# A change to a kernel

A Trainium2 kernel in raw Bass for eight cores. Each change is traced through the code before it is run; then its result is given, and at the end why.

## The inputs

From the reference program:

~~~python
D_MODEL = 1024
BATCH = 8
SEQ = 2048
DEPTH = 1
DEC_BATCH = 32
DEC_SEQ = 16
S5_GROUP = 16
S5_GROUPS = 32
S5_WIDTH = S5_GROUP * S5_GROUPS
S5_STATE = 64
LRU_WIDTH = D_MODEL
LRU_HEADS = 16
LRU_HEAD_DIM = LRU_WIDTH // LRU_HEADS
LRU_C = 8.0
CONV_W = 4
IN_COLS = 2 * S5_WIDTH + 2 * LRU_WIDTH + 2 * D_MODEL
EPS = 1e-6
DT_MIN = 1e-3
DT_MAX = 1e-1
def setup_inputs(seed: int = 0) -> dict:
    key = jax.random.key(seed)
    ks = jax.random.split(key, 32)
    f = jnp.float32
    nrm = lambda k, s, sc: sc * jax.random.normal(k, s, f)
    x_prompt = nrm(ks[0], (BATCH, SEQ, D_MODEL), 1.0)
    x_sample = nrm(ks[1], (DEC_BATCH, DEC_SEQ, D_MODEL), 1.0)
    state_s5 = nrm(ks[2], (DEPTH, DEC_BATCH, S5_GROUPS, S5_STATE, 2), 0.3)
    state_lru = nrm(ks[3], (DEPTH, DEC_BATCH, LRU_WIDTH), 0.5)
    state_conv = nrm(ks[4], (DEPTH, DEC_BATCH, CONV_W - 1, LRU_WIDTH), 1.0)
    ln_gain = 1.0 + nrm(ks[5], (DEPTH, D_MODEL), 0.05)
    w_in = nrm(ks[6], (DEPTH, D_MODEL, IN_COLS), D_MODEL ** -0.5)
    s5_lambda_re = -0.5 * jnp.exp(nrm(ks[7], (DEPTH, S5_GROUPS, S5_STATE), 0.05))
    s5_lambda_im = (math.pi * jnp.arange(S5_STATE, dtype=f)[None, None, :]
                    + nrm(ks[8], (DEPTH, S5_GROUPS, S5_STATE), 0.02))
    s5_log_dt = jax.random.uniform(ks[9], (DEPTH, S5_GROUPS), f,
                                   math.log(DT_MIN), math.log(DT_MAX))
    s5_b_re = nrm(ks[10], (DEPTH, S5_GROUPS, S5_STATE, S5_GROUP), (2.0 * S5_GROUP) ** -0.5)
    s5_b_im = nrm(ks[11], (DEPTH, S5_GROUPS, S5_STATE, S5_GROUP), (2.0 * S5_GROUP) ** -0.5)
    s5_c_re = nrm(ks[12], (DEPTH, S5_GROUPS, S5_GROUP, S5_STATE), S5_STATE ** -0.5)
    s5_c_im = nrm(ks[13], (DEPTH, S5_GROUPS, S5_GROUP, S5_STATE), S5_STATE ** -0.5)
    s5_d = nrm(ks[14], (DEPTH, S5_GROUPS, S5_GROUP), 1.0)
    w_glu = nrm(ks[15], (DEPTH, S5_WIDTH, S5_WIDTH), S5_WIDTH ** -0.5)
    b_glu = nrm(ks[16], (DEPTH, S5_WIDTH), 0.01)
    conv_w = nrm(ks[17], (DEPTH, CONV_W, LRU_WIDTH), CONV_W ** -0.5)
    conv_b = nrm(ks[18], (DEPTH, LRU_WIDTH), 0.01)
    lru_wa = nrm(ks[19], (DEPTH, LRU_HEADS, LRU_HEAD_DIM, LRU_HEAD_DIM), LRU_HEAD_DIM ** -0.5)
    lru_ba = nrm(ks[20], (DEPTH, LRU_HEADS, LRU_HEAD_DIM), 0.01)
    lru_wx = nrm(ks[21], (DEPTH, LRU_HEADS, LRU_HEAD_DIM, LRU_HEAD_DIM), LRU_HEAD_DIM ** -0.5)
    lru_bx = nrm(ks[22], (DEPTH, LRU_HEADS, LRU_HEAD_DIM), 0.01)
    a_c = jax.random.uniform(ks[23], (DEPTH, LRU_WIDTH), f, 0.9, 0.999)
    a_base = a_c ** (1.0 / LRU_C)
    lru_lambda = jnp.log(a_base) - jnp.log1p(-a_base)
    w_pa = nrm(ks[24], (DEPTH, S5_WIDTH, D_MODEL), S5_WIDTH ** -0.5)
    w_pb = nrm(ks[25], (DEPTH, LRU_WIDTH, D_MODEL), LRU_WIDTH ** -0.5)
    w_out = nrm(ks[26], (DEPTH, D_MODEL, D_MODEL), D_MODEL ** -0.5)
    final_gain = 1.0 + nrm(ks[27], (D_MODEL,), 0.05)
    return {'x_prompt': x_prompt, 'x_sample': x_sample, 'state_s5': state_s5,
            'state_lru': state_lru, 'state_conv': state_conv, 'ln_gain': ln_gain,
            'w_in': w_in, 's5_lambda_re': s5_lambda_re, 's5_lambda_im': s5_lambda_im,
            's5_log_dt': s5_log_dt, 's5_b_re': s5_b_re, 's5_b_im': s5_b_im,
            's5_c_re': s5_c_re, 's5_c_im': s5_c_im, 's5_d': s5_d, 'w_glu': w_glu,
            'b_glu': b_glu, 'conv_w': conv_w, 'conv_b': conv_b, 'lru_wa': lru_wa,
            'lru_ba': lru_ba, 'lru_wx': lru_wx, 'lru_bx': lru_bx, 'lru_lambda': lru_lambda,
            'w_pa': w_pa, 'w_pb': w_pb, 'w_out': w_out, 'final_gain': final_gain}
~~~

## The kernel

This version passes the check below. Parts that the changes do not touch are left out, as marked.

~~~python
import numpy as np
import concourse.bass as bass
import concourse.mybir as mybir
from concourse.bass_utils import run_bass_kernel_spmd
F32 = mybir.dt.float32
BF16 = mybir.dt.bfloat16
I32 = mybir.dt.int32
AF = mybir.ActivationFunctionType
ALU = mybir.AluOpType
NCORES = 8
D = 1024
NTOK = 2048 + 64
NT, HB, NU = 704, 352, 3
NC = NT // 8
NPC = 80
NBLK, NPAIR = 17, 9
RING, AHEAD = 8, 6
NXR = 12
PAD, GB = 4, 358
NG = 2 * NT + 2 * GB
NCP = NC
TWO_PI = float(2 * np.pi)
KZ, KC, K1, K8, NK = 0, 8, 8, 15, 16
FV_CW, FV_CB, FV_BA, FV_BX, FV_LAM, FV_BG, FV_LNG, NFV = 0, 32, 40, 48, 56, 64, 68, 76
class Arena:
    def __init__(self, ap, off=0):
        self.ap = ap
        self.off = off
    def take(self, shape, dt=F32):
        n = int(np.prod(shape[1:]))
        words = (n + 1) // 2 if dt == BF16 else n
        assert self.off + words <= self.ap.shape[1], (self.off, words, self.ap.shape)
        v = self.ap[:, self.off:self.off + words]
        self.off += words
        if dt != F32:
            v = v.bitcast(dt)
        if len(shape) == 3:
            v = v.rearrange("p (a b) -> p a b", b=shape[2])
        elif len(shape) == 4:
            v = v.rearrange("p (a b c) -> p a b c", b=shape[2], c=shape[3])
        return v
class Chain:
    def __init__(self, eng, sem):
        self.eng, self.sem, self.n, self.prior = eng, sem, 0, None
    def ready(self):
        if self.prior is not None:
            self.eng.wait_ge(*self.prior)
        return self.eng
    def put(self, ins, sem=None):
        if sem is None:
            self.n += 1
            ins.then_inc(self.sem, 1)
            self.prior = (self.sem, self.n)
        else:
            ins.then_inc(sem, 1)
            self.prior = (sem, 1)
def plan():
    for p in range(3):
        yield "norm", p, 0
    yield "ua", 0, 0
    yield "ua", 1, 0
    yield "norm", 3, 1
    yield "ua", 2, 0
    yield "ua", 3, 0
    yield "shin", 0, 0
    yield "za", 0, 0
    yield "za", 1, 0
    yield "norm", 4, 1
    yield "za", 2, 0
    yield "za", 3, 0
    yield "norm", 5, 1
    for i in range(4):
        yield "ua", i, 1
    yield "shin", 0, 1
    yield "norm", 6, 2
    yield "norm", 7, 2
    for q in range(4):
        yield "bct", q, 0
    yield "kv", 0, 0
    yield "z", 0, 0
    for q in range(4):
        yield "toep", q, 0
    yield "norm", 8, 2
    for i in range(4):
        yield "za", i, 1
    yield "z", 1, 0
    for i in range(4):
        yield "ua", i, 2
    yield "shin", 0, 2
    yield "y", 0, 0
    for i in range(4):
        yield "za", i, 2
    yield "z", 0, 1
    yield "y", 1, 0
    yield "shout", 0, 0
    yield from zbs(0, 6)
    yield "z", 1, 1
    yield "y", 0, 1
    yield from zbs(6, 10)
    yield "glu", 0, 0
    yield "z", 0, 2
    yield "y", 1, 1
    yield "shout", 0, 1
    yield from zbs(10, 15)
    yield "z", 1, 2
    yield "y", 0, 2
    yield from zbs(15, 20)
    yield "glu", 0, 1
    yield "y", 1, 2
    yield "shout", 0, 2
    yield from zbs(20, 24)
    for j in range(9):
        if j < 8:
            yield "ub", j, 0
        if j > 0:
            yield "gate", j - 1, 2
            yield "exp", j - 1, 0
        if j < 8:
            yield "ub", j, 1
        if j > 0:
            yield "ga", j - 1, 0
            yield "sqrt", j - 1, 0
        if j == 1:
            yield "glu", 0, 2
        if j < 8:
            yield "gate", j, 0
            yield "ub", j, 2
            yield "cast", j, 1
        if j > 0:
            yield "ga", j - 1, 1
        if j < 8:
            yield "gate", j, 1
        yield "rec", j, 0
        if j > 0:
            yield "decay", j - 1, 0
            yield "ga", j - 1, 2
    for c in range(8):
        for u in range(NU):
            if (c, u) == (7, 2):
                for b in range(4):
                    yield "out", b, 0
            yield "merge", c, u
    for b in range(4, NBLK):
        yield "out", b, 0
def zbs(a, b):
    for n in range(a, b):
        yield "zb", n // 3, n % 3
FRONT = ("norm", "ua", "za", "zb", "ub", "merge", "out")
COLS = {"ua": 0, "za": 4, "ub": 8, "zb": 16, "ga": 24, "gb": 32, "pa": 40, "pb": 48}
def tables():
    front, side, ring = {}, {}, []
    nf = ns = 0
    for stage, k, u in plan():
        if stage in FRONT:
            front[stage, k, u] = nf
            nf += 1
        names = {"merge": ["gb", "pa", "pb"]}.get(stage, [stage])
        for name in names:
            if name in COLS and (name, k) not in ring:
                ring.append((name, k))
        parts = {"bct": 1, "kv": 1, "toep": 1, "z": 2, "y": 2, "glu": 4, "gate": 2, "ga": 1, "merge": 2}.get(stage, 0)
        for q in range(parts):
            side[stage, k, u, q] = ns
            ns += 1
    return front, side, ring
def build_program():
    nc = bass.Bass("TRN2", target_bir_lowering=False)
    def din(name, shape, dt=F32):
        return nc.dram_tensor(name, list(shape), dt, kind="ExternalInput").ap()
    def dout(name, shape, dt=F32):
        return nc.dram_tensor(name, list(shape), dt, kind="ExternalOutput").ap()
    def dmid(name, shape, dt):
        return nc.dram_tensor(name, list(shape), dt, kind="Internal").ap()
    def sb(name, shape, dt=F32):
        return nc.alloc_sbuf_tensor(name, list(shape), dt).ap()
    def sem(name):
        return nc.alloc_semaphore(name)
    x_all = din("x_all", [NTOK, D])
    w_in_h = din("w_in_h", [40, 128, 1024])
    w_glu_h = din("w_glu_h", [128, 4, 512])
    w_pa_h = din("w_pa_h", [8, 128, 512])
    w_pb_h = din("w_pb_h", [8, 128, 1024])
    w_out_h = din("w_out_h", [128, 8, 1024])
    wa_h = din("wa_h", [128, 8, 128])
    wx_h = din("wx_h", [128, 8, 128])
    fvec_h = din("fvec_h", [128, NFV])
    ln_h = din("ln_h", [128, D])
    fg_h = din("fg_h", [128, D])
    s5prm_h = din("s5prm_h", [128, 3, 16])
    s5b_h = din("s5b_h", [128, 2, 16, 16])
    s5c_h = din("s5c_h", [128, 2, 16, 16])
    dmask_h = din("dmask_h", [128, 512])
    ident_h = din("ident_h", [128, 128])
    kvec_h = din("kvec_h", [128, NK])
    cvec_h = din("cvec_h", [128, NC])
    st_h_h = din("st_h_h", [128, 8, 5])
    st_halo_h = din("st_halo_h", [128, 8, 5, 3])
    st_s5_h = din("st_s5_h", [128, 2, 16, 5])
    y_all = dout("y_all", [NTOK, D])
    o_h = dout("o_h", [128, 8, 5])
    o_halo = dout("o_halo", [128, 8, 5, 3])
    o_s5 = dout("o_s5", [128, 2, 16, 5])
    d_u = [dmid(f"d_u{u}", [128, 8, 4 * NC], BF16) for u in range(NU)]
    d_y = [dmid(f"d_y{u}", [128, 8, 4 * NC], BF16) for u in range(NU)]
    hT = sb("hT", [128, 8, PAD + NTOK], BF16)
    ybz_w = sb("ybz_w", [128, 8448])
    gz_w = sb("gz_w", [128, 4224])
    ring = [sb(f"ring{i}", [128, 1024], BF16) for i in range(RING)]
    wab_w = sb("wab_w", [128, 1024])
    glu_w = sb("glu_w", [128, 1024])
    fvec = sb("fvec", [128, NFV])
    ident = sb("ident", [128, 128])
    identp = sb("identp", [128, 240], BF16)
    clam = sb("clam", [128, 8])
    hv = sb("hv", [128, 32])
    R8 = sb("R8", [128, 16])
    hst = sb("hst", [128, 8, 5])
    halo = sb("halo", [128, 8, 5, 3])
    s5st = sb("s5st", [128, 2, 16, 5])
    statA = sb("statA", [128, 4, 4])
    statB = sb("statB", [128, NXR, 4])
    small = sb("small", [128, 364])
    R = sb("R", [128, 24512])
    slot = [nc.alloc_psum_tensor(f"slot{i}", [128, 1024], F32).ap() for i in range(4)]
    szb = ybz_w.bitcast(BF16).rearrange("p (j t) -> p j t", j=8)
    sza = gz_w.bitcast(BF16).rearrange("p (j t) -> p j t", j=4)
    wa_bd = wab_w[:, 0:512].bitcast(BF16).rearrange("p (a b) -> p a b", b=128)
    wx_bd = wab_w[:, 512:1024].bitcast(BF16).rearrange("p (a b) -> p a b", b=128)
    w_glu = glu_w.bitcast(BF16).rearrange("p (a b) -> p a b", b=512)
    A = Arena(R)
    ua = [A.take([128, 8, 4, NC], BF16) for _ in range(NU)]
    U8 = [A.take([128, 8, 4, NC], BF16) for _ in range(NU)]
    U8 = [U8[2], U8[0], U8[1]]
    T_off = A.off
    ZR, ZI, WR, WI, S1, S2 = (A.take([128, 8, NC]) for _ in range(6))
    Sp = [[A.take([128, 8, NC], BF16) for _ in range(2)] for _ in range(2)]
    T_end = A.off
    CC, CS, R8T = (A.take([128, 16, NC]) for _ in range(3))
    K_off = A.off
    Toep = A.take([128, 32, 128], BF16)
    BcT = A.take([128, 16, 2, 128], BF16)
    Cc2 = A.take([128, 16, 2, 128], BF16)
    sga = [R[:, off:off + 1056].bitcast(BF16) for off in [4224 + 1056 * k for k in range(4)] + [1056 * k for k in range(4)]]
    A = Arena(R, T_off)
    xc, rb, ig = ([A.take([128, NG]) for _ in range(2)] for _ in range(3))
    a2 = A.take([128, NG])
    xcb = [A.take([128, 2 * GB], BF16) for _ in range(2)]
    A = Arena(R, T_off)
    mT = A.take([128, 8, NTOK], BF16)
    ma = [A.take([128, NT]) for _ in range(2)]
    mb = [A.take([128, NT]) for _ in range(2)]
    sgb = [A.take([128, NT], BF16) for _ in range(2)]
    xr = [A.take([128, D]) for _ in range(3)]
    fg = A.take([128, D])
    xr += [glu_w, wab_w] + [R[:, 1056 * k:1056 * k + D] for k in range(3)] + [gz_w[:, D * k:D * k + D] for k in range(4)]
    w_out = R[:, 4224:4224 + 4096].bitcast(BF16).rearrange("p (a b) -> p a b", b=1024)
    junkB = ybz_w[:, 0:512].bitcast(BF16)
    xt = [R[:, 2816 + 1024 * i:2816 + 1024 * i + 1024] for i in range(4)]
    ln = wab_w
    b2 = glu_w[:, 0:512].rearrange("p (r a b) -> p r a b", r=2, b=16)
    c2 = glu_w[:, 512:1024].rearrange("p (r a b) -> p r a b", r=2, b=16)
    A = Arena(ybz_w, 4224)
    xsb = [A.take([128, D], BF16) for _ in range(4)]
    TA, TB = (A.take([128, 8, 8, 16]) for _ in range(2))
    Kv = TA.rearrange("p a b c -> p (a b c)")[:, 0:256].bitcast(BF16)
    A = Arena(R[:, T_off:T_end])
    Gz = [A.take([128, 16, 8, 16]) for _ in range(2)]
    PWre, PWim = (A.take([128, 16, NK]) for _ in range(2))
    Bre, Bim = (A.take([128, 16, 16]) for _ in range(2))
    dmask = A.take([128, 512])
    A = Arena(R[:, K_off:])
    KA, KG, MAG = (A.take([128, 16, NK]) for _ in range(3))
    pNI = A.take([128, 16, NK], I32)
    pNF, pHS, PC, PS_, FRK = (A.take([128, 16, NK]) for _ in range(5))
    tb = A.take([128, 16, 16])
    CHT = A.take([128, 16, NC])
    cNI, FRC, cHS = CS.bitcast(I32), CC, CC
    A = Arena(small)
    prm = A.take([128, 3, 16])
    kvec = A.take([128, NK])
    cvec = A.take([128, NC])
    dt_, are, angt, nr, t1, t2, den, cre, cim, FRK8 = (A.take([128, 16]) for _ in range(10))
    yv, av, xv, zv, z2, pv = (A.take([128, 8]) for _ in range(6))
    lam_re, lam_im, logdt = prm[:, 0, :], prm[:, 1, :], prm[:, 2, :]
    ncim = sb("ncim", [128, 16, 16])
    tmpR, tmpI = small[:, 0:40].rearrange("p (a b) -> p a b", b=5), small[:, 40:80].rearrange("p (a b) -> p a b", b=5)
    front, side, wl = tables()
    place = {key: n for n, key in enumerate(wl)}
    def bc_last(ap2, n):
        return ap2.unsqueeze(2).broadcast_to([128, ap2.shape[1], n])
    def bc_mid(ap2, n):
        return ap2.unsqueeze(1).broadcast_to([128, n, ap2.shape[1]])
    def grp(ap4, two, gi):
        return ap4[two * 64:two * 64 + 64, gi, :, :].rearrange("p a b -> p (a b)")
    def rows_of(b):
        return min(128, NTOK - 128 * b), 128 * b
    def fs(key):
        return slot[front[key] % 2]
    def ss(key):
        return slot[2 + side[key] % 2]
    def halves(ps):
        return ps.rearrange("p (b x) -> p b x", b=2)[:, :, 0:HB]
    def two(ap):
        return ap.rearrange("p (b x) -> p b x", b=2)
    def unit(ap, u):
        return ap[:, NT * u:NT * u + NT]
    def wide(u):
        return HB if u < 2 else GB
    def tap_in(key, u, w):
        return fs(key).rearrange("p (b x) -> p b x", b=2)[:, :, 1 + w:1 + w + wide(u)]
    def sample_v(key):
        return fs(key)[:, 798:874].rearrange("p (s l) -> p s l", l=19)
    def part(ap, u):
        return ap[:, NT * u:NT * u + 2 * wide(u)]
    def gaps(ap):
        return ap[:, 2048:NG].rearrange("p (s l) -> p s l", l=19)
    def gated(key, u):
        return ss(key).rearrange("p (b x) -> p b x", b=2)[:, :, 0:wide(u)]
# ... lines 319 to 328 left out
    s_wd = [sem(f"wd{i}") for i in range(RING)]
    s_ua, s_za, s_zb, s_ga = (sem(n) for n in ("uad", "zad", "zbd", "gad"))
    s_du = [sem(f"du{u}") for u in range(NU)]
    s_u8 = [sem(f"u8{u}") for u in range(NU)]
# ... lines 333 to 343 left out
    for stage, k, u in plan():
# ... lines 345 to 351 left out
        elif stage == "zb":
            fdone.append((s_zb, n + 1))
        elif stage == "ub":
            fdone.append((s_cv, 3 * n + 3))
# ... lines 356 to 370 left out
        elif stage == "y":
            sdone += [(s_ge, 4 * u + 2 * k + q + 1) for q in range(2)]
        elif stage == "glu":
            sdone += [(s_yg, 4 * u + q + 1) for q in range(4)]
        elif stage == "gate":
            sdone += [(s_r, n + 1), (s_i, n + 1)]
    def sp(e):
        def xrload(b):
            n, r0 = rows_of(b)
            e.dma_start(out=xr[b % NXR][0:n, :], in_=x_all[r0:r0 + n, :]).then_inc(s_xr[b % NXR], 16)
        def xload(b):
            n, r0 = rows_of(b)
            if b >= 4:
                e.wait_ge(s_xb, b - 3)
            e.dma_start(out=xt[b % 4][0:n, :], in_=x_all[r0:r0 + n, :]).then_inc(s_xl[b % 4], 16)
# ... lines 386 to 390 left out
        for stage, k, u in plan():
            if stage == "norm":
                for b in range(2 * k + 4, NBLK if k == 5 else 2 * k + 6):
                    if k <= 5:
                        xload(b)
# ... lines 396 to 439 left out
    def pe(e):
        def bank_ab(key):
            f = front[key]
            if f >= 2:
                e.wait_ge(*fdone[f - 2])
            return fs(key)
        def bank_cd(key):
            s = side[key]
            if s >= 2:
                e.wait_ge(*sdone[s - 2])
            return ss(key)
        def chunk(name, k, u):
            n = place[name, k]
            if u == 0:
                e.wait_ge(s_wd[n % RING], 16 * (n // RING + 1))
            return ring[n % RING].rearrange("p (a b) -> p a b", b=128)
        def win(name, k, u, out):
            w = chunk(name, k, u)
            t0 = PAD + NT * u
            for h in range(2):
                for kk in range(8):
                    m = e.matmul(out[:, 512 * h:512 * h + HB], lhsT=w[:, kk, :], rhs=hT[:, kk, t0:t0 + HB], start=kk == 0, stop=kk == 7)
                t0 += HB
            return m
        e.wait_ge(s_vset, 1)
        for stage, k, u in plan():
# ... lines 466 to 481 left out
            elif stage == "ub":
# ... lines 483 to 486 left out
                for h in range(2):
                    t0 = NT * u + wide(u) * h
                    cols = PAD + (wide(u) if u < 2 or h == 0 else 640 - GB)
                    for kk in range(8):
                        m = e.matmul(out[:, 512 * h:512 * h + cols], lhsT=w[:, kk, :], rhs=hT[:, kk, t0:t0 + cols], start=kk == 0, stop=kk == 7)
# ... lines 492 to 534 left out
            elif stage == "y":
# ... lines 536 to 539 left out
                for q in range(2):
                    psv = bank_cd((stage, k, u, q)).rearrange("p (b x) -> p b x", b=2)[:, :, 0:HB].rearrange("p b (g c) -> p b g c", g=4)
                    i = 2 * k + q
                    for term in range(3):
                        for gl in range(4):
                            for w in range(2):
                                g = 8 * i + 2 * gl + w
                                gp, h = 4 * i + gl, slice(64 * w, 64 * w + 64)
                                if term == 0:
                                    m = e.matmul(psv[:, w, gl, :], lhsT=Toep[:, 16 * w + gp, :], rhs=U8[u][:, g % 8, g // 8, :], start=gl == 0, stop=False)
                                else:
                                    m = e.matmul(psv[:, w, gl, :], lhsT=Cc2[h, gp, term - 1, :], rhs=Sp[k][term - 1][h, 4 * q + gl, :], start=False, stop=term == 2 and gl == 3)
                    m.then_inc(s_s, 1)
            elif stage == "glu":
                if u == 0:
                    e.wait_ge(s_glw, 16)
# ... lines 556 to 563 left out
            elif stage == "gate":
                if n3 == 0:
                    e.wait_ge(s_wab, 32)
                if u == 1:
                    e.wait_ge(s_xcm, k + 1)
                else:
                    e.wait_ge(s_xcb, 2 * k + 1 + u // 2)
                for q, w in ((0, wa_bd), (1, wx_bd)):
# ... lines 572 to 609 left out
    def act(e):
# ... lines 611 to 628 left out
        def squares(k):
            for b in range(2 * k, min(2 * k + 2, NBLK)):
                m, _ = rows_of(b)
                st = statA[0:m, b % 4, :]
                e.wait_ge(s_xl[b % 4], 16 * (b // 4 + 1))
                if b >= 4:
                    e.wait_ge(s_f, front["norm", b // 2 - 2, (b // 2 - 2) // 3] + 1)
                    e.wait_ge(s_xb, b - 3)
                e.activation(out=xsb[b % 4][0:m, :], in_=xt[b % 4][0:m, :], func=AF.Square, accum_out=st[:, 0:1]).then_inc(s_sq, 1)
                e.wait_ge(s_sq, b + 1)
                e.activation(out=st[:, 1:2], in_=st[:, 0:1], func=AF.Sqrt, bias=1e-6, scale=1.0 / D).then_inc(s_sd, 1)
        squares(0)
        for stage, k, u in plan():
# ... lines 642 to 645 left out
            if stage == "norm":
# ... lines 647 to 664 left out
                if k < NPAIR - 1:
                    e.copy(out=hT[:, :, r0:r0 + 256].rearrange("p k (b t) -> p b k t", b=2), in_=psv).then_inc(s_hT, 1)
                else:
                    e.copy(out=hT[:, :, r0:r0 + 64], in_=psv[:, 0, :, 0:64]).then_inc(s_hT, 1)
            elif stage == "ua":
# ... lines 670 to 676 left out
            elif stage == "zb":
                if n == 12:
                    e.wait_ge(s_s, side["toep", 3, 0, 0] + 1)
                e.activation(out=two(unit(szb[:, k, :], u)), in_=halves(fs(key)), func=AF.Silu).then_inc(s_zb, 1)
            elif stage == "kv":
                e.wait_ge(s_av, 1)
# ... lines 683 to 691 left out
            elif stage == "y":
                for q in range(2):
                    e.wait_ge(s_s, side[stage, k, u, q] + 1)
                    psv = ss((stage, k, u, q)).rearrange("p (b x) -> p b x", b=2)[:, :, 0:HB].rearrange("p b (g c) -> p b g c", g=4)
                    e.activation(out=U8[u][:, :, 2 * k + q, :].rearrange("p (g w) c -> p w g c", w=2), in_=psv, func=AF.Gelu_apprx_tanh).then_inc(s_ge, 1)
            elif stage == "glu":
                for q in range(4):
                    e.wait_ge(s_s, side[stage, k, u, q] + 1)
# ... lines 700 to 742 left out
            elif stage == "ga":
# ... lines 744 to 746 left out
                if n == 12:
                    e.wait_ge(s_gtm, 3)
                    e.wait_ge(s_s, side["glu", 0, 2, 3] + 1)
                e.wait_ge(s_s, side[stage, k, u, 0] + 1)
                e.activation(out=two(unit(sga[k], u)), in_=halves(ss((stage, k, u, 0))), func=AF.Tanh, scale=0.5).then_inc(s_ga, 1)
# ... lines 752 to 758 left out
            elif stage == "out":
# ... lines 760 to 762 left out
                if k == 0:
                    e.wait_ge(s_s, side["merge", 7, 1, 1] + 1)
                else:
                    e.wait_ge(s_sqB, k)
                e.activation(out=junkB[0:m, :], in_=xr[k % NXR][0:m, :], func=AF.Square, accum_out=st[:, 0:1]).then_inc(s_sqB, 1)
                e.wait_ge(s_sqB, k + 1)
                e.activation(out=st[:, 1:2], in_=st[:, 0:1], func=AF.Sqrt, bias=1e-6, scale=1.0 / D).then_inc(s_sdB, 1)
    def dve(e):
        c = Chain(e, s_vs)
        def tt(out, a, b, op, to=None):
            c.put(c.ready().tensor_tensor(out=out, in0=a, in1=b, op=op), to)
        def ts(out, a, s1, op0, s2=None, op1=None):
            if op1 is None:
                c.put(c.ready().tensor_scalar(out=out, in0=a, scalar1=s1, scalar2=None, op0=op0))
            else:
                c.put(c.ready().tensor_scalar(out=out, in0=a, scalar1=s1, scalar2=s2, op0=op0, op1=op1))
        def cp(out, a):
            c.put(c.ready().tensor_copy(out=out, in_=a))
        def norm(b):
            n, _ = rows_of(b)
            st = statA[0:n, b % 4, :]
            if b == 0:
                e.wait_ge(s_ln, 16)
            e.wait_ge(s_sd, b + 1)
            e.reciprocal(out=st[:, 2:3], in_=st[:, 1:2]).then_inc(s_rcp, 1)
            e.wait_ge(s_rcp, b + 1)
            e.scalar_tensor_tensor(out=xsb[b % 4][0:n, :], in0=xt[b % 4][0:n, :], scalar=st[:, 2:3], in1=ln[0:n, :], op0=ALU.mult, op1=ALU.mult).then_inc(s_xb, 1)
        def family(half, k0, Xre, Xim):
            G = slice(8 * half, 8 * half + 8)
            def pw(p):
                return p[:, G, k0:k0 + 8].unsqueeze(3).broadcast_to([128, 8, 8, 16])
            def bb(x):
                return x[:, G, :].unsqueeze(2).broadcast_to([128, 8, 8, 16])
            tt(TA, pw(PWre), bb(Xre), ALU.mult)
            tt(TB, pw(PWim), bb(Xim), ALU.mult)
            yield G
            tt(TA, pw(PWre), bb(Xim), ALU.mult)
            tt(TB, pw(PWim), bb(Xre), ALU.mult)
            yield G
# ... lines 802 to 858 left out
        for half in range(2):
            norm(8 + 4 * half)
            for r, G in enumerate(family(half, KZ, Bre, Bim)):
                m = c.ready().tensor_tensor(out=flat(Gz[r][:, G]), in0=flat(TA), in1=flat(TB), op=ALU.add if r else ALU.subtract)
                if r:
                    m.then_inc(s_gz, 1)
                    c.prior = (s_gz, half + 1)
                else:
                    c.put(m)
                norm(9 + 4 * half + r)
            norm(11 + 4 * half)
        norm(16)
        lamv = fvec[:, FV_LAM:FV_LAM + 8]
        ts(yv, lamv, -1.0, ALU.mult)
        tt(av, yv, lamv, ALU.max, to=s_av)
        for half in range(2):
            for r, G in enumerate(family(half, KC, c2[:, 0, :, :], c2[:, 1, :, :])):
                o = Cc2[:, G, r, :]
                if r == 0:
                    m = c.ready().tensor_tensor(out=o, in0=flat(TA), in1=flat(TB), op=ALU.subtract)
                else:
                    m = c.ready().scalar_tensor_tensor(out=o, in0=flat(TA), scalar=-1.0, in1=flat(TB), op0=ALU.mult, op1=ALU.subtract)
                m.then_inc(s_c2, 1)
                c.prior = (s_c2, 2 * half + r + 1)
        c.ready()
        e.wait_ge(s_s, side["kv", 0, 0, 0] + 1)
        for w in range(2):
            psv = ss(("kv", 0, 0, 0)).rearrange("p (w x) -> p w x", w=2)[:, w, 0:256]
            e.tensor_tensor(out=Kv[:, 256 * w:256 * w + 256], in0=psv, in1=dmask[:, 256 * w:256 * w + 256], op=ALU.add).then_inc(s_kv, 1)
        e.wait_ge(s_xv, 1)
        ts(zv, xv, 2.0, ALU.add)
        c.put(c.ready().reciprocal(out=zv, in_=zv))
        tt(zv, zv, xv, ALU.mult)
        tt(z2, zv, zv, ALU.mult)
        ts(pv, z2, 1.0 / 11, ALU.mult, 1.0 / 9, ALU.add)
        for cst in (1.0 / 7, 1.0 / 5, 1.0 / 3, 1.0):
            tt(pv, pv, z2, ALU.mult)
            ts(pv, pv, cst, ALU.add)
        tt(pv, pv, zv, ALU.mult)
        ts(yv, yv, 0.0, ALU.max)
        c.put(c.ready().scalar_tensor_tensor(out=pv, in0=pv, scalar=2.0, in1=yv, op0=ALU.mult, op1=ALU.add))
        ts(clam, pv, -8.0, ALU.mult)
        ts(hv[:, 0:8], fvec[:, FV_BA:FV_BA + 8], 0.5, ALU.mult)
        ts(hv[:, 8:16], fvec[:, FV_BX:FV_BX + 8], 0.5, ALU.mult)
        ts(hv[:, 16:24], clam, 0.5, ALU.mult)
        ts(hv[:, 24:28], fvec[:, FV_BG:FV_BG + 4], 0.5, ALU.mult)
        c.ready()
        e.wait_ge(s_hs2, 5)
        for stage, k, u in plan():
            key = (stage, k, u)
            n = 3 * k + u
            if stage == "z" and (k, u) == (0, 0):
                for q in range(4):
                    e.wait_ge(s_s, side["bct", q, 0, 0] + 1)
            if stage == "z":
                v = 2 * u + k
                G = slice(8 * k, 8 * k + 8)
                cc, cs, r8 = CC[:, G, :], CS[:, G, :], R8T[:, G, :]
                fl = lambda ap: ap.rearrange("p a c -> p (a c)")
                if v > 0:
                    e.wait_ge(s_sp, v)
                if v == 4:
                    for tab in (CC, CS):
                        e.tensor_copy(out=tab[:, :, 80:88].rearrange("p a (s c) -> p a s c", c=2), in_=tab[:, :, 0:2].unsqueeze(2).broadcast_to([128, 16, 4, 2])).then_inc(s_vs, 1)
                    e.memset(R8T[:, :, 80:88:2], 0.0).then_inc(s_vs, 1)
                    e.wait_ge(s_vs, c.n + 3)
                nf = 1 if u < 2 else 5
                for q in range(2):
                    sl = slice(4 * q, 4 * q + 4)
                    psv = ss((stage, k, u, q)).rearrange("p (b x) -> p b x", b=2)[:, :, 0:HB].rearrange("p b (g r c) -> p b g r c", g=2, r=2)
                    four = lambda ap: ap[:, sl, :].rearrange("p (b g) c -> p b g c", b=2)
                    e.wait_ge(s_s, side[stage, k, u, q] + 1)
                    e.tensor_tensor(out=four(ZR), in0=psv[:, :, :, 0, :], in1=four(cc), op=ALU.mult)
                    e.tensor_tensor(out=four(S1), in0=psv[:, :, :, 1, :], in1=four(cs), op=ALU.mult)
                    e.tensor_tensor(out=four(ZI), in0=psv[:, :, :, 1, :], in1=four(cc), op=ALU.mult)
                    e.tensor_tensor(out=four(S2), in0=psv[:, :, :, 0, :], in1=four(cs), op=ALU.mult).then_inc(s_zd, 1)
                r8b = R8[:, G].unsqueeze(2).broadcast_to([128, 8, nf])
                e.tensor_tensor(out=tmpR[:, :, 0:nf], in0=s5st[:, 0, G, 0:nf], in1=r8b, op=ALU.mult)
                e.tensor_tensor(out=tmpI[:, :, 0:nf], in0=s5st[:, 1, G, 0:nf], in1=r8b, op=ALU.mult).then_inc(s_v, 1)
                e.wait_ge(s_zd, 2 * v + 2)
                e.tensor_tensor(out=ZR, in0=ZR, in1=S1, op=ALU.add)
                e.tensor_tensor(out=ZI, in0=ZI, in1=S2, op=ALU.subtract).then_inc(s_z1, 1)
                e.wait_ge(s_v, 5 * v + 1)
                e.wait_ge(s_z1, v + 1)
                for Z, tmp in ((ZR, tmpR), (ZI, tmpI)):
                    m = e.tensor_tensor(out=Z[:, :, 0:1], in0=Z[:, :, 0:1], in1=tmp[:, :, 0:1], op=ALU.add)
                    if u == 2:
                        m = e.tensor_tensor(out=Z[:, :, 80:88:2], in0=Z[:, :, 80:88:2], in1=tmp[:, :, 1:5], op=ALU.add)
                m.then_inc(s_v, 1)
                e.wait_ge(s_v, 5 * v + 2)
                e.tensor_tensor_scan(out=fl(WR), data0=fl(r8), data1=fl(ZR), initial=0.0, op0=ALU.mult, op1=ALU.add).then_inc(s_v, 1)
                e.tensor_tensor_scan(out=fl(WI), data0=fl(r8), data1=fl(ZI), initial=0.0, op0=ALU.mult, op1=ALU.add).then_inc(s_v, 1)
                e.wait_ge(s_v, 5 * v + 4)
                e.tensor_tensor(out=S2, in0=WI, in1=cs, op=ALU.mult)
                e.tensor_tensor(out=S1, in0=WR, in1=cc, op=ALU.mult)
                e.tensor_tensor(out=ZI, in0=WR, in1=cs, op=ALU.mult)
                e.tensor_tensor(out=ZR, in0=WI, in1=cc, op=ALU.mult).then_inc(s_v, 1)
                e.wait_ge(s_v, 5 * v + 5)
                if v > 1:
                    e.wait_ge(s_s, side["y", k, u - 1, 1] + 1)
                e.tensor_tensor(out=Sp[k][0][:, :, 1:NC], in0=S1[:, :, 0:NC - 1], in1=S2[:, :, 0:NC - 1], op=ALU.subtract).then_inc(s_vs, 1)
                e.tensor_tensor(out=Sp[k][1][:, :, 1:NC], in0=ZR[:, :, 0:NC - 1], in1=ZI[:, :, 0:NC - 1], op=ALU.add).then_inc(s_vs, 1)
                c.n += 2 if v != 4 else 5
                e.wait_ge(s_vs, c.n)
                for r in range(2):
                    m = e.tensor_copy(out=Sp[k][r][:, :, 0:1], in_=s5st[:, r, G, 0:1])
                    if u == 2:
                        m = e.tensor_copy(out=Sp[k][r][:, :, 80:88:2], in_=s5st[:, r, G, 1:5])
                m.then_inc(s_spf, 1)
                e.wait_ge(s_spf, v + 1)
                last = slice(NC - 1, NC) if u < 2 else slice(NPC - 1, NPC)
                e.tensor_tensor(out=s5st[:, 0, G, 0:1], in0=S1[:, :, last], in1=S2[:, :, last], op=ALU.subtract)
                m = e.tensor_tensor(out=s5st[:, 1, G, 0:1], in0=ZR[:, :, last], in1=ZI[:, :, last], op=ALU.add)
                if u == 2:
                    e.tensor_tensor(out=s5st[:, 0, G, 1:5], in0=S1[:, :, 81:88:2], in1=S2[:, :, 81:88:2], op=ALU.subtract)
                    m = e.tensor_tensor(out=s5st[:, 1, G, 1:5], in0=ZR[:, :, 81:88:2], in1=ZI[:, :, 81:88:2], op=ALU.add)
                m.then_inc(s_sp, 1)
            elif stage == "glu":
                e.wait_ge(s_ya[u], 128)
                e.wait_ge(s_za, 4 * u + 4)
                yz = sza[:, :, NT * u:NT * u + NT]
                e.tensor_tensor(out=yz.rearrange("p i (t c) -> p i t c", t=8), in0=ua[u].rearrange("p t i c -> p i t c"),
                                in1=yz.rearrange("p i (t c) -> p i t c", t=8), op=ALU.mult).then_inc(s_gtm, 1)
                e.wait_ge(s_gtm, u + 1)
                for q in range(4):
                    e.wait_ge(s_gsg, 4 * u + q + 1)
                    o = two(yz[:, q, :])
                    e.scalar_tensor_tensor(out=o, in0=halves(ss((stage, k, u, q))), scalar=1.0, in1=o, op0=ALU.add, op1=ALU.mult).then_inc(s_yg, 1)
            elif stage == "rec":
                new, old = k < 8, k > 0
                sn, so, j = k % 2, (k - 1) % 2, k - 1
                cw = [fvec[:, FV_CW + 4 * k + w:FV_CW + 4 * k + w + 1] for w in range(3)]
                def tap(v, w):
                    if not new:
                        return
                    if w == 0:
                        e.wait_ge(s_ub, 3 * k + v + 1)
                    else:
                        e.wait_ge(s_cv, 9 * k + 3 * v + w)
                    o = part(xc[sn], v).rearrange("p (b x) -> p b x", b=2)
                    e.scalar_tensor_tensor(out=o, in0=tap_in(("ub", k, v), v, w), scalar=cw[w], in1=o, op0=ALU.mult, op1=ALU.add).then_inc(s_cv, 1)
                def cast(v):
                    if not new:
                        return
                    m = 3 * k + v
                    if m >= 2:
                        e.wait_ge(s_s, side["gate", (m - 2) // 3, (m - 2) % 3, 1] + 1)
                    e.wait_ge(s_cv, 3 * m + 3)
                    e.tensor_copy(out=xcb[m % 2][:, 0:2 * wide(v)], in_=part(xc[sn], v)).then_inc(s_xcb, 1)
                tap(0, 0)
                tap(0, 1)
                tap(0, 2)
                tap(1, 0)
                cast(0)
                tap(1, 1)
                if old:
                    e.wait_ge(s_i, 3 * k)
                    e.scalar_tensor_tensor(out=ig[so], in0=ig[so], scalar=1.0, in1=xc[so], op0=ALU.add, op1=ALU.mult).then_inc(s_g1, 1)
                tap(1, 2)
                tap(2, 0)
                tap(2, 1)
                if old:
                    e.wait_ge(s_q, k)
                    e.wait_ge(s_g1, k)
                    e.tensor_tensor(out=ig[so], in0=ig[so], in1=a2, op=ALU.mult).then_inc(s_gg, 1)
                tap(2, 2)
                if old:
                    e.wait_ge(s_gg, k)
                    e.tensor_copy(out=gaps(ig[so])[:, :, 2], in_=hst[:, j, 1:5])
                    e.wait_ge(s_a, k)
                    e.memset(gaps(rb[so])[:, :, 2], 0.0).then_inc(s_gap, 1)
                cast(2)
                if old:
                    e.wait_ge(s_gap, k)
                    e.tensor_tensor_scan(out=rb[so], data0=rb[so], data1=ig[so], initial=hst[:, j, 0:1], op0=ALU.mult, op1=ALU.add).then_inc(s_scan, 1)
                    e.wait_ge(s_scan, k)
                    if j == 0:
                        e.wait_ge(s_zb, 24)
                    e.tensor_tensor(out=szb[:, j, 0:2048], in0=rb[so][:, 0:2048], in1=szb[:, j, 0:2048], op=ALU.mult)
                    Y = szb[:, j, 2048:NTOK].rearrange("p (s l) -> p s l", l=16)
                    e.tensor_tensor(out=Y, in0=gaps(rb[so])[:, :, 3:19], in1=Y, op=ALU.mult).then_inc(s_yb, 1)
            elif stage == "merge":
                b = n % 2
                if n == 0:
                    e.wait_ge(s_yb, 8)
                    e.wait_ge(s_hst, 8)
                e.wait_ge(s_ga, n + 1)
                e.wait_ge(s_s, side[stage, k, u, 0] + 1)
                if n >= 2:
                    e.wait_ge(s_mT, n - 1)
                for h in range(2):
                    nat = lambda ap: two(ap)[:, h, :].rearrange("p (c t) -> p c t", t=8)
                    m = e.scalar_tensor_tensor(out=nat(ma[b]), in0=nat(unit(sga[k], u)), scalar=1.0,
                                               in1=halves(ss((stage, k, u, 0)))[:, h, :].rearrange("p (t c) -> p c t", t=8), op0=ALU.add, op1=ALU.mult)
                m.then_inc(s_ma, 1)
                e.wait_ge(s_tgb, n + 1)
                e.wait_ge(s_s, side[stage, k, u, 1] + 1)
                e.scalar_tensor_tensor(out=two(mb[b]), in0=two(sgb[b]), scalar=1.0, in1=halves(ss((stage, k, u, 1))), op0=ALU.add, op1=ALU.mult).then_inc(s_mb, 1)
                e.wait_ge(s_ma, n + 1)
                e.wait_ge(s_mb, n + 1)
                e.scalar_tensor_tensor(out=unit(mT[:, k, :], u), in0=ma[b], scalar=0.5, in1=mb[b], op0=ALU.mult, op1=ALU.add).then_inc(s_mT, 1)
            elif stage == "out":
                m, _ = rows_of(k)
                st = statB[0:m, k % NXR, :]
                X = xr[k % NXR][0:m, :]
                if k == 0:
                    e.wait_ge(s_fg, 16)
                e.wait_ge(s_xr[k % NXR], 16 * (k // NXR + 1))
                e.wait_ge(s_f, front[key] + 1)
                e.scalar_tensor_tensor(out=X, in0=fs(key)[0:m, :], scalar=0.5, in1=X, op0=ALU.mult, op1=ALU.add).then_inc(s_ra, 1)
                e.wait_ge(s_sdB, k + 1)
                e.reciprocal(out=st[:, 2:3], in_=st[:, 1:2]).then_inc(s_rcB, 1)
                e.wait_ge(s_rcB, k + 1)
                e.scalar_tensor_tensor(out=X, in0=X, scalar=st[:, 2:3], in1=fg[0:m, :], op0=ALU.mult, op1=ALU.mult).then_inc(s_fin, 1)
    def pool(e):
        src = {"ua": 0, "za": 4, "ub": 8, "zb": 16, "ga": 24, "gb": 32}
        def load(n):
            name, k = wl[n]
            if n >= RING:
                was, kw = wl[n - RING]
                if was in ("pa", "pb"):
                    e.wait_ge(s_s, side["merge", kw, 2, 0 if was == "pa" else 1] + 1)
                else:
                    if was == "ga":
                        e.wait_ge(s_s, side[was, kw, 2, 0] + 1)
                    else:
                        e.wait_ge(s_f, front["merge" if was == "gb" else was, kw, 2] + 1)
            if name == "pa":
                e.dma_start(out=ring[n % RING][:, 0:512], in_=w_pa_h[k]).then_inc(s_wd[n % RING], 16)
            elif name == "pb":
                e.dma_start(out=ring[n % RING], in_=w_pb_h[k]).then_inc(s_wd[n % RING], 16)
            else:
                e.dma_start(out=ring[n % RING], in_=w_in_h[src[name] + k]).then_inc(s_wd[n % RING], 16)
        for n in range(4):
            load(n)
        e.wait_ge(s_xb, 4)
        for n in range(4, RING):
            load(n)
        for stage, k, u in plan():
            n = 3 * k + u
            if stage in COLS and u == 2:
                n8 = place[stage, k] + AHEAD
                if RING <= n8 < len(wl):
                    load(n8)
            elif stage == "merge" and u == 2:
                for name in ("gb", "pa", "pb"):
                    n8 = place[name, k] + AHEAD
                    if RING <= n8 < len(wl):
                        load(n8)
            if stage == "z" and u == 1 and k == 0:
                e.wait_ge(s_c2, 4)
                e.wait_ge(s_kv, 2)
                e.dma_start(out=w_glu, in_=w_glu_h).then_inc(s_glw, 16)
                e.wait_ge(s_xb, NBLK)
                e.dma_start(out=wa_bd, in_=wa_h).then_inc(s_wab, 16)
                e.dma_start(out=wx_bd, in_=wx_h).then_inc(s_wab, 16)
            elif stage == "rec" and k > 0:
                e.wait_ge(s_scan, k)
                e.tensor_copy(out=hst[:, k - 1, 0:1], in_=rb[(k - 1) % 2][:, 2047:2048])
                e.tensor_copy(out=hst[:, k - 1, 1:5], in_=gaps(rb[(k - 1) % 2])[:, :, 18]).then_inc(s_hst, 1)
            elif stage == "merge" and u == 2 and 3 <= k:
                if k == 3:
                    e.wait_ge(s_ma, 12)
                    for kk in range(8):
                        e.dma_start(out=w_out[:, kk, :], in_=w_out_h[:, kk, :]).then_inc(s_wo, 16)
    with nc.Block() as block:
        block.sync(sp)
        block.tensor(pe)
        block.scalar(act)
        block.vector(dve)
        block.gpsimd(pool)
    return nc
_CACHE = {}
def _host_layout(inp, core):
    f = np.float32
    g = lambda k: np.asarray(inp[k], dtype=f)
    b0 = 4 * core
    d = {}
    d["x_all"] = np.ascontiguousarray(np.concatenate([g("x_prompt")[core], g("x_sample")[b0:b0 + 4].reshape(64, D)], axis=0))
    return d
def _shared_layout(inp):
    f = np.float32
    g = lambda k: np.asarray(inp[k], dtype=f)
    d = {}
    w_in = g("w_in")[0]
    d["w_in_h"] = np.ascontiguousarray(w_in.reshape(8, 128, 40, 128).transpose(2, 1, 0, 3).reshape(40, 128, 1024))
    fm = lambda w, kc: np.ascontiguousarray(w.reshape(kc, 128, w.shape[1]).transpose(1, 0, 2))
    d["w_glu_h"] = fm(g("w_glu")[0], 4)
    fc = lambda w, kc: np.ascontiguousarray(w.reshape(kc, 128, 8, 128).transpose(2, 1, 0, 3).reshape(8, 128, kc * 128))
    d["w_pa_h"] = fc(g("w_pa")[0], 4)
    d["w_pb_h"] = fc(g("w_pb")[0], 8)
    d["w_out_h"] = fm(g("w_out")[0], 8)
    for nm, src in (("wa_h", "lru_wa"), ("wx_h", "lru_wx")):
        w = g(src)[0]
        bd = np.zeros((128, 8, 128), f)
        for h in range(16):
            two, jp = h % 2, h // 2
            bd[two * 64:two * 64 + 64, jp, two * 64:two * 64 + 64] = w[h]
        d[nm] = bd
    vecf = lambda v: np.ascontiguousarray(v.reshape(-1, 128).T)
    fv = np.zeros((128, NFV), f)
    cw = g("conv_w")[0]
    fv[:, FV_CW:FV_CW + 32] = cw.reshape(4, 8, 128).transpose(2, 1, 0).reshape(128, 32)
    fv[:, FV_CB:FV_CB + 8] = vecf(g("conv_b")[0])
    fv[:, FV_BA:FV_BA + 8] = vecf(g("lru_ba")[0].reshape(-1))
    fv[:, FV_BX:FV_BX + 8] = vecf(g("lru_bx")[0].reshape(-1))
    fv[:, FV_LAM:FV_LAM + 8] = vecf(g("lru_lambda")[0])
    fv[:, FV_BG:FV_BG + 4] = vecf(g("b_glu")[0])
    fv[:, FV_LNG:FV_LNG + 8] = vecf(g("ln_gain")[0])
    d["fvec_h"] = fv
    d["ln_h"] = np.ascontiguousarray(np.broadcast_to(g("ln_gain")[0][None, :], (128, D)))
    d["fg_h"] = np.ascontiguousarray(np.broadcast_to(g("final_gain")[None, :], (128, D)))
    def gp_layout(a):
        sh = a.shape[2:]
        a = a.reshape(16, 2, 64, *sh)
        perm = (1, 2, 0) + tuple(range(3, 3 + len(sh)))
        return np.ascontiguousarray(a.transpose(*perm).reshape(128, 16, *sh))
    lam_re, lam_im = g("s5_lambda_re")[0], g("s5_lambda_im")[0]
    logdt = np.broadcast_to(g("s5_log_dt")[0][:, None], (32, 64))
    d["s5prm_h"] = np.ascontiguousarray(np.stack([gp_layout(lam_re), gp_layout(lam_im), gp_layout(np.ascontiguousarray(logdt))], axis=1))
    d["s5b_h"] = np.ascontiguousarray(np.stack([gp_layout(g("s5_b_re")[0]), gp_layout(g("s5_b_im")[0])], axis=1))
    cT = lambda c: gp_layout(np.ascontiguousarray(c.transpose(0, 2, 1)))
    d["s5c_h"] = np.ascontiguousarray(np.stack([cT(g("s5_c_re")[0]), cT(g("s5_c_im")[0])], axis=1))
    dd = g("s5_d")[0].reshape(16, 2, 16)
    dm = np.zeros((8, 16, 2, 16, 16), f)
    for ch in range(16):
        dm[7, ch, :, :, ch] = dd[:, :, ch].T
    d["dmask_h"] = np.ascontiguousarray(dm.reshape(128, 512))
    d["ident_h"] = np.eye(128, dtype=f)
    kv = np.concatenate([np.arange(7, -1, -1), np.arange(1, 9)]).astype(f)
    d["kvec_h"] = np.ascontiguousarray(np.broadcast_to(kv[None, :], (128, NK)))
    d["cvec_h"] = np.ascontiguousarray(np.broadcast_to(np.arange(1, NCP + 1, dtype=f)[None, :], (128, NCP)))
    return d
def _state_layout(inp, core):
    f = np.float32
    b0 = 4 * core
    d = {}
    sl = np.asarray(inp["state_lru"], f)[0, b0:b0 + 4]
    sth = np.zeros((128, 8, 5), f)
    sth[:, :, 1:5] = sl.reshape(4, 8, 128).transpose(2, 1, 0)
    d["st_h_h"] = sth
    sc = np.asarray(inp["state_conv"], f)[0, b0:b0 + 4]
    stc = np.zeros((128, 8, 5, 3), f)
# ... lines 1202 to 1208 left out
def kernel(**inputs):
# ... lines 1210 to 1220 left out
    R = res.results
# ... lines 1222 to 1224 left out
    def s5_out(o, idx):
        a = o[:, :, :, idx].reshape(2, 64, 2, 16, len(idx))
        return a.transpose(4, 3, 0, 1, 2).reshape(len(idx), 32, 64, 2)
    def h_out(o, idx):
        return o[:, :, idx].transpose(2, 1, 0).reshape(len(idx), D)
    def c_out(o, idx):
        return o[:, :, idx, :].transpose(2, 3, 1, 0).reshape(len(idx), 3, D)
# ... lines 1232 to 1240 left out
~~~

## The check

Each version is built for the chip and then run in the instruction-level simulator with its race detector on. The run must end, and the outputs must be finite and agree with the reference within bounds. A version can fail by a data race, a semaphore race, a deadlock, NaN or inf, wrong values, a read of memory that it has not written, or a refusal by the build. The simulator fills memory that was never written with NaN and refuses most reads of bytes that still belong to an earlier tile.

## Change 1, to the kernel above

~~~diff
--- before.py
+++ after.py
@@ -93,22 +93,22 @@
     yield "z", 0, 1
     yield "y", 1, 0
     yield "shout", 0, 0
-    yield from zbs(0, 6)
+    yield from zbs(0, 3)
     yield "z", 1, 1
     yield "y", 0, 1
-    yield from zbs(6, 10)
+    yield from zbs(3, 6)
     yield "glu", 0, 0
     yield "z", 0, 2
     yield "y", 1, 1
     yield "shout", 0, 1
-    yield from zbs(10, 15)
+    yield from zbs(6, 8)
     yield "z", 1, 2
     yield "y", 0, 2
-    yield from zbs(15, 20)
+    yield from zbs(8, 10)
     yield "glu", 0, 1
     yield "y", 1, 2
     yield "shout", 0, 2
-    yield from zbs(20, 24)
+    yield from zbs(10, 12)
     for j in range(9):
         if j < 8:
             yield "ub", j, 0
@@ -120,6 +120,7 @@
         if j > 0:
             yield "ga", j - 1, 0
             yield "sqrt", j - 1, 0
+            yield from zbs(10 + 2 * j, 12 + 2 * j if j < 7 else 10 + 2 * j)
         if j == 1:
             yield "glu", 0, 2
         if j < 8:
@@ -1032,8 +1033,7 @@
                     e.wait_ge(s_gap, k)
                     e.tensor_tensor_scan(out=rb[so], data0=rb[so], data1=ig[so], initial=hst[:, j, 0:1], op0=ALU.mult, op1=ALU.add).then_inc(s_scan, 1)
                     e.wait_ge(s_scan, k)
-                    if j == 0:
-                        e.wait_ge(s_zb, 24)
+                    e.wait_ge(s_zb, 3 * j + 3)
                     e.tensor_tensor(out=szb[:, j, 0:2048], in0=rb[so][:, 0:2048], in1=szb[:, j, 0:2048], op=ALU.mult)
                     Y = szb[:, j, 2048:NTOK].rearrange("p (s l) -> p s l", l=16)
                     e.tensor_tensor(out=Y, in0=gaps(rb[so])[:, :, 3:19], in1=Y, op=ALU.mult).then_inc(s_yb, 1)
~~~

### Trace

1. The hunks in order.
 - Hunk 1, `plan()`: the `zbs` ranges before the `j` loop shrink from 0–24 to 0–12 (0–3, 3–6, 6–8, 8–10, 10–12).
 - Hunk 2, `plan()`: inside the loop, after `"sqrt", j - 1`, `zbs(10 + 2*j, 12 + 2*j)` for j = 1..6, empty for j = 7 and 8. It alters `front`, `wl` (ring places), PSUM slots 0 and 1, and the queue order of PE, ACT and Pool.
 - Hunk 3, DVE `rec`: `s_zb` is awaited as 3j+3 for every j instead of 24 once.

2. Are all 24 `zb` units still issued, once each? Before the loop come n = 0..11. In the loop j=1 gives 12, 13; j=2 gives 14, 15; j=3 gives 16, 17; j=6 gives 22, 23; j=7 gives `zbs(24, 24)`, empty; j=8 gives `zbs(26, 26)`, empty. All 24 appear once in ascending order, so `fdone.append((s_zb, n + 1))` still counts correctly.

3. Does the weight ring still load before use and release in time? Places: ua 0–3, za 4–7, zb0–zb3 8–11, ub0 12, ub1 13, ga0 14, zb4 15, ub2 16, ga1 17, zb5 18, ub3 19, ga2 20, ub4 21, ga3 22, zb6 23, ub5 24, ga4 25, zb7 26, ub6 27, ga5 28, ub7 29, ga6 30, ga7 31, then merge from 32.
 - First: zb4 (15) is loaded at zb1's u=2 and waits for place 7, za3, whose u=2 is earlier. ub2 (16) is loaded at zb2's u=2 and waits for zb0.
 - Middle: ga1's u=2 in j=2 loads 23 (zb6) into slot 7, waiting for place 15 = zb4, whose u=2 came earlier in j=2. zb5's u=2 in j=3 loads 24 after ub2.
 - Last: zb7's u=2 in j=6 loads 32 after place 24 = ub5; ga7's u=2 in j=8 loads 37 after ub7.
 Every load is triggered ahead of its first use, and each release is a stage earlier in the plan. The plan order of the ring closes on `n8 = place[stage, k] + AHEAD`.

4. Is the weaker `e.wait_ge(s_zb, 3 * j + 3)` enough? The DVE multiply touches only `szb[:, j, ...]`, written by n = 3j, 3j+1, 3j+2 on ACT, the only incrementer of `s_zb`, in ascending n. For j=0 the value 3 covers zb0; for j=4 the value 15 covers zb4 u=0..2; for j=7 the value 24 is the old total. ACT's `if n == 12` wait still precedes the first write to `szb[:, 4, ...]`, which starts at word 4·1056 = 4224, where `xsb` begins. This wait covers its data.

5. How do the PSUM slots rotate in the loop? `fs(key)` is `slot[front[key] % 2]`, and `bank_ab` does `e.wait_ge(*fdone[f - 2])`. `gate`, `ga` and `glu` are not in `FRONT`. In j=1 the front stages run ub(1,0) = f, ub(1,1) = f+1, zb n=12 = f+2, zb n=13 = f+3, ub(1,2) = f+4. So zb n=12 reuses the slot of ub(1,0), and zb n=13 that of ub(1,1). Formerly the stage at f+2 was ub(1,2), which stood after `glu` and `gate` in the plan.

6. What releases ub(1,0)? The plan walk appends `(s_cv, 3*n + 3)` with n = 3k+u = 3, so `s_cv >= 12`. The increments of `s_cv` are DVE's in `tap`, nine per k. After `rec` 0 the value is 9. The tenth to twelfth are `tap(0, 0)`, `tap(0, 1)`, `tap(0, 2)` of `rec` 1. Hence PE cannot start zb n=12 until DVE has run `tap(0, 2)` in `rec` 1. The PE branch that handles `zb` is left out, but `bank_ab` is the printed way to its `fs(key)` slot, and without that wait zb would overwrite ub(1,0) before its taps are read.

7. Can DVE reach `rec` 1 at that point? In the j=1 plan the order is: ub(1,0), gate(0,2), exp, ub(1,1), ga(0,0), sqrt, zb 12, zb 13, `"glu", 0, 2`, gate(1,0), ub(1,2), ..., `"rec", 1`. DVE walks the same plan and meets `glu` (0,2) before `rec` 1. In that stage it runs `e.wait_ge(s_gsg, 4 * u + q + 1)`, with u=2 and q=0: `s_gsg >= 9`. It then reads `halves(ss((stage, k, u, q)))`, the slot of PE's `glu` product, so it cannot skip ahead.

8. What raises `s_gsg` to 9? That value is the first glu quarter of u=2, produced on ACT, whose branch begins `e.wait_ge(s_s, side[stage, k, u, q] + 1)`. The increment line itself is left out. The wait is on PE having completed `glu` (0,2), part 0. PE's queue holds that `glu` after zb 12 and zb 13. ACT too meets zb 12 before `glu`, and its Silu reads the unfilled `fs(key)`.

9. The cycle, with values: PE at zb 12 waits for `s_cv >= 12` while it is 9; DVE at `glu` (0,2) waits for `s_gsg >= 9` while it is 8; ACT waits on zb 12 from PE. PE's glu matmuls stand behind PE's own wait. The Trainium skill's architecture page gives each engine its own instruction stream, and its Tensor engine page says matmuls start and complete in program order, with only weight loads pulled ahead. Nothing can move glu past the stalled zb, and Pool raises neither semaphore.

10. Did the earlier order have the same cycle? There, the j=1 front stages before `glu` were ub(1,0) and ub(1,1), which wait on ub(0,1) and ub(0,2), with `s_cv` 6 and 9, both met within `rec` 0. `glu` (0,2) therefore ran on PE, then gate(1,0) waited on `rec` 1's cast. The cycle comes from inserting two front stages before the line `if j == 1: yield "glu", 0, 2`.

11. Would the later trips cycle as well? For j=2, zb 14 waits for `s_cv >= 21` from `rec` 2's `tap(0, 2)`. DVE has no stage before `rec` 2 there, and ub(2,0) reaches it through `s_ub`. zb 15 waits for `tap(1, 2)`, behind `e.wait_ge(s_i, 3 * k)`; gate(1,2) stands earlier on PE and ACT. No cycle on printed lines, so only j=1 binds.

12. Weighing: ring loading, counts and the new `s_zb` value hold. The j=1 cycle among PE, DVE and ACT depends only on queue order, so it occurs on every schedule, and no wrong value is written before it. The forecast is a hang at zb n=12, with PE waiting on `s_cv` and DVE on `s_gsg`. The left-out branches are the remaining uncertainty.

Verdict before the run: it deadlocks (chance of passing: 4 in 100).

### Result

The version deadlocked.

~~~text
DeadlockException: Deadlock detected!
simulate(): machine quiescent with 5 timeline(s) still parked — deadlock:
  Core 0: DVE waits for ACT, ACT waits for PE, PE waits for DVE.
  Core 0: DVE is stuck at I-5758 (EventSemaphore, just before kernel.py:987): gsgd (Sem167) is 8 and must be >= 9. ACT I-4735 (Activation, kernel.py:702) would add 1, but comes 6 instructions after I-4729, where ACT is stuck; 3 more instructions would add to it.
  Core 0: ACT is stuck at I-4729 (EventSemaphore, just before kernel.py:681): f (Sem135) is 50 and must be >= 51. PE I-1883 (Matmult, kernel.py:462) would add 1, but comes 17 instructions after I-1866, where PE is stuck; 71 more instructions would add to it.
  Core 0: PE is stuck at I-1866 (EventSemaphore, just before kernel.py:462): cv (Sem172) is 9 and must be >= 12. DVE I-5767 (TensorScalarPtr, kernel.py:1000) would add 1, but comes 9 instructions after I-5758, where DVE is stuck; 62 more instructions would add to it.
  Core 0: SP is stuck at I-145 (EventSemaphore, just before kernel.py:415): ybd (Sem184) is 0 and must be >= 8. DVE I-5804 (TensorTensor, kernel.py:1039) would add 1, but comes 46 instructions after I-5758, where DVE is stuck; 7 more instructions would add to it.
  Core 0: PL is stuck at I-6479 (EventSemaphore, just before kernel.py:1117): scan (Sem183) is 0 and must be >= 1. DVE I-5800 (TensorScalarPtr, kernel.py:1034) would add 1, but comes 42 instructions after I-5758, where DVE is stuck; 7 more instructions would add to it.
~~~

## Trying a fix

Step 9 of the trace found this cycle: DVE at gsgd 8 of 9, PE at cv 9 of 12, ACT at f 50 of 51. SP on ybd and PL on scan only wait behind DVE. The fault is zb 12 and 13 standing before glu (0, 2).

~~~diff
--- before.py
+++ after.py
@@ -121,7 +121,8 @@
             yield "ga", j - 1, 0
             yield "sqrt", j - 1, 0
-            yield from zbs(10 + 2 * j, 12 + 2 * j if j < 7 else 10 + 2 * j)
         if j == 1:
             yield "glu", 0, 2
+        if j > 0:
+            yield from zbs(10 + 2 * j, 12 + 2 * j if j < 7 else 10 + 2 * j)
         if j < 8:
             yield "gate", j, 0
~~~

PE and ACT now finish glu (0, 2) before zb 12, so DVE reaches rec 1 and lifts s_cv to 12, then 15. Neither tap(0, 2) nor tap(1, 2) needs a later PE stage. Since glu holds no ring place and no front slot, those tables stay the same, and the guard j > 0 keeps units 10 and 11 single. The left-out branches may hide a second fault in the interleaved loop, which is the main risk. Chance of passing: 87 in 100.

The patched version passed the check.

The run bears out the wait cycle and shows that no second fault stops the check; the patched version was not run on a chip. The patch cures the fault: `glu` (0, 2) is no longer queued behind the two zb units, and no wait is weakened. All interleaved units stay in their trips. It gives up only running zb 12 and 13 ahead of `glu`. Placing them after `"gate", j, 0` would likely also do, untested.

## Why change 1 failed

The rule that decides the case comes from the code: `bank_ab` lets PE reuse a front slot only after the reader of two front stages back has finished, while each engine follows the one `plan()` order. Before the change, the two front stages in the trip ahead of `glu` waited only on taps of `rec` 0, so all engines passed `glu` first.

A chip would hang too, by the code and the skill: each engine runs its own stream and waits on semaphores. This was not run.

The trace in hindsight. Steps 5 to 9 decided it, and the message repeats their values.

Step 4 is false where it says "This wait covers its data". `toep` 3 stands before `norm` 8 in `plan()`, so its count does not cover block 16 in `xsb[0]`, which starts at word 4224. ACT's earlier `s_hT` copy for `norm` 8, made from PE's result, is the likely protection; its wait lines are left out.

The doubt in steps 6 and 8 about the left-out `zb` and `s_gsg` lines is settled by the message. Step 11's later trips fit the passing run of the patched version, which leaves their order as it was.

To carry over. When front stages are inserted in a shared plan, find which stage held each reused PSUM slot two front stages back, and check that its reader's engine can get there without needing a stage now queued behind the inserted one.
